# A change to a kernel

A Trainium2 kernel in raw Bass. Each change is traced through the code before it is run; then its result is given, and at the end why.

## The inputs

From the reference program:

~~~python
D_MODEL = 1024
BATCH = 1
SEQ = 128
DEPTH = 2
DEC_BATCH = 1
DEC_SEQ = 512
PAST_LEN = 128
GRID_W = 64
EPS = 1e-6
ML_HEADS = 4
ML_DIM = 64
ML_WIDTH = ML_HEADS * ML_DIM
ML_CHUNK = 128
CM_GROUPS = 4
CM_DIM = 64
CM_WIDTH = CM_GROUPS * CM_DIM
CM_CHUNK = 128
MLA_HEADS = 8
MLA_NOPE = 64
MLA_ROPE = 32
MLA_V = 64
MLA_Q_RANK = 256
MLA_KV_RANK = 256
MLA_WIDTH = MLA_HEADS * MLA_V
MLA_QBLOCK = 128
ROPE_AXIS = MLA_ROPE // 2
ROPE_THETA = 10000.0
MIX_WIDTH = ML_WIDTH + CM_WIDTH + MLA_WIDTH
IN_SPLITS = (ML_WIDTH, ML_WIDTH, ML_WIDTH, ML_WIDTH, ML_HEADS, ML_HEADS, ML_HEADS, ML_HEADS, CM_WIDTH, CM_WIDTH, MLA_Q_RANK, MLA_KV_RANK, MLA_ROPE)
IN_COLS = 4 * ML_WIDTH + 4 * ML_HEADS + 2 * CM_WIDTH + MLA_Q_RANK + MLA_KV_RANK + MLA_ROPE
PEER_HEADS = 8
PEER_NKEYS = 128
PEER_EXPERTS = PEER_NKEYS * PEER_NKEYS
PEER_DKEY = 256
PEER_TOPK = 16
PEER_TOKBLOCK = 128
kernel_name = 'hybrid_mlstm_sgu_mla_peer_diffusion_step'
~~~

The reference program's inputs, by name, type and shape:

~~~text
x_prompt: float32 [1, 128, 1024]
x_sample: float32 [1, 512, 1024]
c: float32 [1, 1024]
cache_mla_ckv: float32 [1, 2, 128, 256]
cache_mla_krope: float32 [1, 2, 128, 32]
state_mlstm_C: float32 [1, 2, 2, 4, 64, 64]
state_mlstm_n: float32 [1, 2, 2, 4, 64]
state_mlstm_m: float32 [1, 2, 2, 4]
c_ctx: float32 [1024]
norm1_g: float32 [2, 1024]
ada_w: float32 [2, 1024, 6144]
ada_b: float32 [2, 6144]
w_in: float32 [2, 1024, 2096]
mlstm_gate_b: float32 [2, 16]
cm_norm_g: float32 [2, 256]
cm_ws: float32 [2, 4, 128, 128]
cm_b: float32 [2, 4, 128]
mla_q_norm_g: float32 [2, 256]
mla_w_uq: float32 [2, 256, 768]
mla_kv_norm_g: float32 [2, 256]
mla_w_ukv: float32 [2, 256, 1024]
w_out: float32 [2, 1024, 1024]
norm2_g: float32 [2, 1024]
peer_w_q: float32 [2, 1024, 2048]
peer_subkeys: float32 [2, 2, 128, 128]
peer_u: float32 [2, 16384, 1024]
peer_v: float32 [2, 16384, 1024]
final_g: float32 [1024]
~~~

## The kernel

This version passes the check below. Parts that the changes do not touch are left out, as marked.

~~~python
import math
from contextlib import ExitStack
import numpy as np
import concourse.bass as bass
from concourse import mybir
F32 = mybir.dt.float32
F32R = mybir.dt.float32r
BF16 = mybir.dt.bfloat16
U32 = mybir.dt.uint32
ALU = mybir.AluOpType
ACT = mybir.ActivationFunctionType
AX = mybir.AxisListType
P = 128
D = 1024
KD = D // P
DEPTH = 2
NT = 5
T = NT * P
NS = 4
EPS = 1e-6
H = 4
HD = 64
AH = 8
ROPE = 32
QK = HD + ROPE
KT = NT + 1
SCALE = float(QK) ** -0.5
RH = 8
TOP = 16
SLOTS = RH * TOP
NKEYS = 128
STAIRS = ((0, 1, 16, 0), (1, 3, 8, 16), (4, 4, 4, 40), (8, 8, 1, 56))
NCAND = 64
MASKED = -1e30
# ... lines 35 to 40 stand in the diff
TD = T - TG
NB = TD // GB
RING = 6
HELD = RING - 1
COLS = 4
BODY = 8
BODIES = NKEYS // BODY
AHEAD_BLOCKS = 12
DIRECT = NKEYS - AHEAD_BLOCKS
AHEAD_PLACES = 8
ROWS_OF = [3 if i < 112 and i % 7 == 3 else 2 if i < DIRECT else 1 if i < DIRECT + 8 else 0 for i in range(NKEYS)]
EXPERTS = NKEYS * NKEYS
PASSES = ((0, 0), (0, 1), (1, 0))
MK, MV, MO, CU, CV, CQ, CKV = range(7)
CMQ, CSMALL = 7, 8
R_A, R_WK, R_WIN, R_EM = range(4)
def col(ap, n):
    return ap.unsqueeze(len(ap.shape)).to_broadcast(list(ap.shape) + [n])
class Counts:
    def __init__(self, nc):
        self.nc = nc
        self.sems = []
        self.cleared = []
    def sem(self, name):
        if self.cleared:
            return self.cleared.pop()
        s = self.nc.alloc_semaphore(name)
        self.sems.append(s)
        return s
def chain_of(eng, sem):
    count = [0]
    def link(ins):
        count[0] += 1
        ins.then_inc(sem, 1)
        eng.wait_ge(sem, count[0])
    return link
def build_program(nc, a, o):
    K = Counts(nc)
    ctx = ExitStack()
    def sb(name, shape, dt=F32, stack=ctx):
        return stack.enter_context(nc.sbuf_tensor(name, shape, dt))
    x = sb("x", [P, NT, D])
    gate2 = sb("gate2", [P, 2, D])
    modT = sb("modT", [P, 4, KD, 2])
    ident = sb("ident", [P, P])
    mod_bias = sb("mod_bias", [P, 6, KD])
    gate_cols = sb("gate_cols", [P, 2, 2, KD])
    rstd = sb("rstd", [P, 16])
    ss = sb("ss", [P, 16])
    eps_one = sb("eps_one", [P, 2])
    eps_col, one_col = eps_one[:, 0:1], eps_one[:, 1:2]
    iota = sb("iota", [P, NKEYS])
    ps = ctx.enter_context(nc.psum_tensor("ps", [P, 8, 512], F32))
    g_dram = nc.dram_tensor("g_dram", [2, 2, D], F32, kind="Internal").ap()
    c_dram = nc.dram_tensor("c_dram", [2, D], F32, kind="Internal").ap()
    ahead_dram = nc.dram_tensor("ahead_dram", [P, AHEAD_BLOCKS, TD], F32, kind="Internal").ap()
    gates_dram = nc.dram_tensor("gates_dram", [P, NKEYS // 4, NB, 4 * GB], F32, kind="Internal").ap()
    def normalise(act, dve, pe, which, n, first=lambda: None, between=lambda t: None):
        sh, sc = 2 * which, 2 * which + 1
        xn, places = n["x_n"], n["places"]
        if act is not None:
            def high(t):
                act.wait_ge(n["ta"], t + 1)
                act.wait_ge(n["td"], t + 1)
                act.activation(n["hi"](t), n["whole"](t), ACT.Copy).then_inc(n["hs"], 1)
            act.activation(rstd[:, 0:NT], ss[:, 0:NT], ACT.Sqrt, bias=eps_col[:, 0:1], scale=1.0 / D).then_inc(n["rt"], 1)
            first()
            for t in range(NT):
                c = 0 if t == 0 else 1
                act.wait_ge(n["tp"], t + 1)
                if t >= places:
                    act.wait_ge(n["ls"], t - places + 1)
                for k in range(4):
                    ins = act.activation(n["whole"](t)[:, k, :], ps[:, 4 + 2 * (t % 2), k * P:(k + 1) * P],
                                         ACT.Identity, bias=modT[:, sh, k, c:c + 1], scale=modT[:, sc, k, c:c + 1])
                ins.then_inc(n["ta"], 1)
                if t >= 1:
                    high(t - 1)
                between(t)
            high(NT - 1)
# ... lines 121 to 176 left out
    def finish_modulation(dve, link, which, norm):
        shift, scale = modT[:, 2 * which, :, :], modT[:, 2 * which + 1, :, :]
        at = 4 if which == 0 else 2
        dve.tensor_tensor(shift, shift, col(mod_bias[:, at, :], 2), ALU.add)
        link(dve.tensor_tensor(scale, scale, col(mod_bias[:, at + 1, :], 2), ALU.add))
# ... lines 182 to 196 left out
    def place(at, *tensors):
        with ExitStack() as stack:
            if at:
                sb(f"below_{tensors[0][0]}", [P, at // 4], stack=stack)
# ... lines 201 to 236 left out
    r_i, r_e, r_f = rowq[:, R_A, :], rowq[:, R_WK, :], rowq[:, R_WIN, :]
    def pj(t, c):
        if c in (MK, MO):
            return proj_a[:, t, (MK, MO).index(c), :]
        return proj_b[:, t, (MV, CU, CV, CQ, CKV).index(c), :]
# ... lines 242 to 251 left out
    with nc.Block() as block:
# ... lines 253 to 272 left out
        def _(dve):
# ... lines 274 to 278 left out
            for j in range(2 * KD):
                if j in FIRST:
                    dve.wait_ge(first_mod["slot"][FIRST.index(j)], 16)
# ... lines 282 to 315 left out
    def project(l):
        def done(c):
            return NT * (c + 1) if c < CMQ else NT * CMQ + 4 * (c - CMQ + 1)
        with nc.Block() as block:
            @block.sync
            def _(sp):
# ... lines 322 to 333 left out
                for j in range(PARTS):
# ... lines 335 to 338 left out
                    if j - MOD_SLOTS in LOW_W[:-2]:
                        load_w(LOW_W.index(j - MOD_SLOTS) + 4)
# ... lines 341 to 378 left out
            def _(act):
# ... lines 380 to 393 left out
                for c in range(9):
# ... lines 395 to 397 left out
                    for i in range(NT if c < CMQ else 4):
# ... lines 399 to 407 left out
                        if c in (CV, CQ, CKV):
                            act.wait_ge(proj_taken, n)
                            at = 3 * i + (CV, CQ, CKV).index(c)
                            act.activation(square_junk[:, :], pj(i, c), ACT.Square, accum_out=ss[:, at:at + 1]).then_inc(sq15, 1)
# ... lines 412 to 415 left out
                    if c == CKV:
                        act.activation(rstd[:, 0:15], ss[:, 0:15], ACT.Sqrt, bias=eps_col[:, 0:1], scale=1.0 / 256).then_inc(root15, 1)
# ... lines 418 to 425 left out
            def _(dve):
# ... lines 427 to 430 left out
                def part(j):
                    dve.wait_ge(mod["slot"][j % MOD_SLOTS], 16 * (j // MOD_SLOTS + 1))
                    modulate(dve, mod, c_rows, ring, junk, j)
                    if j in LOW_W:
                        c = LOW_W.index(j) + 2
# ... lines 436 to 448 left out
                dve.sem_inc(g_ready, 1)
# ... lines 450 to 473 left out
    nf_ready = K.sem("nf_ready")
    log_ready = K.sem("log_ready")
# ... lines 476 to 522 left out
    def mix(l):
# ... lines 524 to 539 left out
        with nc.Block() as block:
# ... lines 541 to 575 left out
            def _(pe):
# ... lines 577 to 610 left out
                for q in range(4):
                    for t in range(NT):
                        at = ((q % 2) * NT + t) * ROWS
                        pe.transpose(ps[:, 6 + q // 2, at:at + ROWS], rowq[:, q, t * P:(t + 1) * P], ident[0:ROWS, 0:ROWS])
# ... lines 615 to 642 left out
                def back(n):
# ... lines 644 to 656 left out
                    if s < NT - 1:
                        for m in range(H):
                            hp, hh = m // 2, m % 2
                            h = hh * 2 + hp
                            at = (H + hh) * (HD + 1)
                            pe.matmul(ps[hp * HD:(hp + 1) * HD, 6, at:at + HD + 1],
# ... lines 663 to 704 left out
                def turn(n):
                    h, t = units[n]
                    pe.wait_ge(p_ready, n + 1)
                    if n >= 1:
                        pe.wait_ge(pt_taken, n)
                    for i in range(len(keys(t)[2])):
                        ins = pe.transpose(ps[:, 2 + i // 4, (i % 4) * P:(i % 4 + 1) * P], prob[:, n % 2, i * P:(i + 1) * P], ident[:, :])
                    ins.then_inc(pt_psum, 1)
# ... lines 713 to 716 left out
                        pe.wait_ge(o_taken, n if n <= SHARED else n - 1)
                    tiles = keys(t)[2]
                    for i, kt in enumerate(tiles):
                        ins = pe.matmul(ps[:, out_bank(n), 0:HD], probT[:, n % 2, i * P:(i + 1) * P], val[:, kt, h * HD:(h + 1) * HD],
                                        start=(i == 0), stop=(i == len(tiles) - 1))
                    ins.then_inc(o_psum, 1)
                lead(0)
                key_products(0)
                key_products(1)
                middle(0)
                key_products(2)
                key_products(3)
                back(0)
                lead(1)
                pe.wait_ge(k_act, AH // 2)
                pe.wait_ge(kr_ready, 1)
                pe.wait_ge(q_turned, AH // 2)
                value_products(0)
                value_products(1)
                middle(1)
                scores(0)
                value_products(2)
                value_products(3)
                back(1)
                lead(2)
                value_products(4)
                value_products(5)
                middle(2)
                pe.wait_ge(v_dve, KT)
                turn(0)
                scores(1)
                back(2)
                lead(3)
                attend(0)
                for n in range(1, SHARED):
                    turn(n)
                    scores(n + 1)
                    m = AHEAD + (n - 1) // 2
                    if n % 2 == 1:
                        middle(m)
                    else:
                        back(m)
                        if m + 1 < STEPS:
                            lead(m + 1)
                    attend(n)
                for n in range(SHARED, UNITS):
                    if n + 1 < UNITS:
                        scores(n + 1)
                    turn(n)
                    if n > SHARED:
                        attend(n - 1)
                attend(UNITS - 1)
                pe.wait_ge(o_taken, UNITS)
                pe.wait_ge(ml_done, NT)
                for t in range(NT):
                    if t >= 2:
                        pe.wait_ge(mt_low, t - 1)
                    for k in range(KD):
                        ins = pe.transpose(ps[:, 2 * (t % 2) + k // 4, (k % 4) * P:(k % 4 + 1) * P], mixed[:, t, k * P:(k + 1) * P], ident[:, :])
                    ins.then_inc(mt_psum, 1)
                for c in range(4):
                    pe.wait_ge(wout_split, c + 1)
                    for t in range(NT):
                        n = c * NT + t
                        if c == 0:
                            pe.wait_ge(mt_low, t + 1)
                        if n >= 4:
                            pe.wait_ge(y_taken, n - 3)
                        for k in range(KD):
                            for i, (ml, wl) in enumerate(PASSES):
                                ins = pe.matmul(ps[:, 4 + n % 4, 0:256], (mix_hi, mix_lo)[ml][:, k, t * P:(t + 1) * P],
                                                (wout_hi, wout_lo)[wl][:, c % 2, k, :],
                                                start=(k == 0 and i == 0), stop=(k == KD - 1 and i == 2))
                        ins.then_inc(y_psum, 1)
            @block.scalar
            def _(act):
                for t in range(NT):
                    ins = act.activation(v1[:, t, :, 0:HD], pj(t, MV).rearrange("p (h e) -> p h e", h=H), ACT.Copy)
                ins.then_inc(v1_ready, 1)
                for t in range(NT):
# ... lines 797 to 806 stand in the diff
                    kt = 0 if t == 0 else t + 1
                    act.activation(cqT[:, :, t * P:(t + 1) * P], ps[:, 4 + t % 2, 0:2 * P].rearrange("p (a b) -> p a b", a=2), ACT.Copy)
# ... lines 809 to 814 stand in the diff
                    act.activation(qT[:, h, P:T], ps[:, b, :], ACT.Copy)
                    act.activation(qT[0:QK, h, 0:P], ps[0:QK, b + 1, 0:P], ACT.Copy).then_inc(q_act, 1)
                act.wait_ge(rows_in, 1)
                act.activation(rowq[:, 1:4, :], rowq[:, 1:4, :], ACT.Exp).then_inc(rows_exp, 1)
                act.activation(r_dec[:, :], r_dec[:, :], ACT.Exp).then_inc(rows_exp, 1)
                act.wait_ge(cols_taken, 1)
                act.wait_ge(early_out, 48)
                act.wait_ge(sgu_taken, 1)
                def weights(n):
                    s, d, t = place_of(n)
                    act.wait_ge(w_psum, n + 1)
                    if n >= 2:
                        act.wait_ge(sw_ready, n - 1)
                    for m in range(H):
                        h = (m % 2) * 2 + m // 2
                        ins = act.activation(wT[:, d, m * P:(m + 1) * P], ps[:, 5, m * P:(m + 1) * P], ACT.Exp,
                                             bias=cols[:, R_A * NT + t, 32 * d + h:32 * d + h + 1])
                    ins.then_inc(w_exp, 1)
                def exponentials(n):
                    h, t = units[n]
                    lo, hi, _ = keys(t)
                    act.wait_ge(max_ready, n + 1)
                    if n >= 2:
                        act.wait_ge(pt_psum, n - 1)
                    b = score_bank(n)
                    act.activation(prob[:, n % 2, 0:hi - lo],
                                   ps[:, b:b + 2, :].rearrange("p a b -> p (a b)")[:, 0:hi - lo], ACT.Exp,
                                   bias=amax[:, n % 4, 1:2], scale=SCALE, accum_out=amax[:, n % 4, 2:3]).then_inc(p_ready, 1)
                weights(0)
                for g in range(AH // 2):
                    b = 2 * (g % 2)
                    act.wait_ge(k_psum, g + 1)
                    for i in range(2):
                        part = slice(i * HD, (i + 1) * HD)
                        act.activation(kT[0:HD, 2 * g + i, 0:512], ps[part, b, :], ACT.Copy)
                        ins = act.activation(kT[0:HD, 2 * g + i, 512:768], ps[part, b + 1, 0:256], ACT.Copy)
                    ins.then_inc(k_act, 1)
                weights(1)
                act.wait_ge(q_turned, AH // 2)
                exponentials(0)
                weights(2)
                exponentials(1)
                weights(3)
                for n in range(1, SHARED):
                    exponentials(n + 1)
                    m = AHEAD + (n - 1) // 2
                    if n % 2 == 0 and m + 1 < STEPS:
                        weights(m + 1)
                for n in range(SHARED + 1, UNITS):
                    exponentials(n)
                def high_wout(c):
                    act.wait_ge(wout_slot[c % 2], 16 * (c // 2 + 1))
                    if c >= 2:
                        act.wait_ge(y_psum, NT * (c - 1))
                    act.activation(wout_hi[:, c % 2, :, :], wout[c % 2], ACT.Copy).then_inc(wout_high, 1)
                act.wait_ge(o_taken, UNITS)
                act.wait_ge(ml_done, NT)
                high_wout(0)
                for t in range(NT):
                    act.wait_ge(mt_psum, t + 1)
                    act.activation(mix_hi[:, :, t * P:(t + 1) * P], turned_mix(t), ACT.Copy).then_inc(mt_high, 1)
                high_wout(1)
                high_wout(2)
                high_wout(3)
                for t in range(NT):
                    for c in range(4):
                        act.wait_ge(x_mixed[c], t + 1)
                    squares(act, c_squares, t, t, mixed[:, 0, :])
            @block.gpsimd
            def _(pool):
                for c in range(4):
                    pool.wait_ge(wout_high, c + 1)
                    pool.tensor_tensor(wout_lo[:, c % 2, :, :], wout[c % 2], wout_hi[:, c % 2, :, :],
                                       ALU.subtract).then_inc(wout_split, 1)
            @block.vector
            def _(dve):
                link = chain_of(dve, b_chain)
                dve.memset(v1[:, :, :, HD:HD + 1], 1.0).then_inc(v1_ready, 1)
                dve.memset(cn[:, :, 0, :, :], 0.0)
                dve.memset(r_b[:, :], 0.0)
# ... lines 895 to 909 left out
                dve.scalar_tensor_tensor(r_e[:, :], r_f[:, :], -1.0, r_f[:, :], ALU.mult, ALU.min).then_inc(nf_ready, 1)
# ... lines 911 to 916 left out
                dve.wait_ge(log_ready, 2)
                link(dve.scalar_tensor_tensor(r_f[:, :], r_f[:, :], 0.0, r_e[:, :], ALU.min, ALU.subtract))
# ... lines 919 to 946 left out
                dve.sem_inc(rows_in, 1)
# ... lines 948 to 954 left out
                for h in range(0, AH, 2):
# ... lines 956 to 961 left out
                    dve.sem_inc(q_turned, 1)
# ... lines 963 to 966 left out
                dve.sem_inc(cols_taken, 1)
# ... lines 968 to 981 left out
                def taken(n):
# ... lines 983 to 987 left out
                    dve.sem_inc(nd_taken, 1)
                    if s < NT - 1:
                        to = 5 if s == 0 else s + 1
                        for m in range(H):
# ... lines 992 to 994 left out
                            at = (H + hh) * (HD + 1)
                            ins = dve.scalar_tensor_tensor(cn[part, d, to, hh, :], cn[part, d, s, hh, :],
                                                           dec[part, d * H + h, t:t + 1],
                                                           ps[part, 6, at:at + HD + 1], ALU.mult, ALU.add)
# ... lines 999 to 1060 left out
                for n in range(SHARED, UNITS):
# ... lines 1062 to 1067 left out
                    if 0 <= t < NT and n % 2 == 1:
                        link(dve.tensor_tensor(mixed[:, t, 0:256], mixed[:, t, 0:256], bwd[:, t, :], ALU.add))
                        link(dve.tensor_tensor(mixed[:, t, 0:256], mixed[:, t, 0:256], proj_a[:, t, 1, :], ALU.mult))
                        dve.sem_inc(ml_done, 1)
# ... lines 1072 to 1077 left out
                for c in range(4):
                    for t in range(NT):
# ... lines 1080 to 1083 left out
                        dve.sem_inc(y_taken, 1)
# ... lines 1085 to 1126 left out
    index = topv_flat[:, NT * SLOTS:NT * SLOTS + TG].rearrange("p (t s) -> p t s", t=GT)
# ... lines 1128 to 1130 left out
    held_rows = sb("held_rows", [P, HELD, 2, D], stack=s75)
# ... lines 1132 to 1192 left out
    def retrieve(l):
        with nc.Block() as block:
# ... lines 1195 to 1275 left out
            def _(act):
# ... lines 1277 to 1298 left out
                for n in range(AHEAD_BLOCKS):
# ... lines 1300 to 1305 left out
                    if n == 6:
                        act.wait_ge(gate_in, 1)
                        act.activation(best[:, :, :, :], best[:, :, :, :], ACT.Exp).then_inc(gate_exp, 1)
# ... lines 1309 to 1313 left out
            def _(dve):
# ... lines 1315 to 1338 left out
                def pairs(h):
# ... lines 1340 to 1343 left out
                    dve.sem_inc(cand_used, 1)
                for j in range(2 * RH):
# ... lines 1346 to 1351 left out
                    dve.sem_inc(sc_taken, 1)
# ... lines 1353 to 1363 left out
                dve.sem_inc(gate_in, 1)
# ... lines 1365 to 1382 left out
                flat = posf[:, :, :, :].rearrange("p a t s -> p (a t) s")
                for r in range(TOP):
                    dve.tensor_scalar(hot_at(r), flat, float(r), None, ALU.is_equal).then_inc(hot_ready, 1)
                for r in range(TOP):
                    at = hot_at(r).rearrange("p n (s h) -> p n s h", h=RH)
                    dve.wait_ge(hot_ready, r + 1)
                    dve.tensor_tensor(at, at, topf[:, :, :, r, :].rearrange("p a t h -> p (a t) h").unsqueeze(2).to_broadcast([P, 2 * NT, TOP, RH]),
                                      ALU.mult).then_inc(hot_times, 1)
                dve.wait_ge(gate_exp, 1)
                link(dve.tensor_reduce(gsum[:, 0, :, :].rearrange("p t h -> p (t h)"),
                                       best[:, :, :, :].rearrange("p t h s -> p (t h) s"), AX.X, ALU.add))
                link(dve.reciprocal(gsum[:, 1, :, :], gsum[:, 0, :, :]))
                link(dve.tensor_tensor(shares.rearrange("p t (s h) -> p t h s", h=RH), best[:, :, :, :],
                                       col(gsum[:, 1, :, :], TOP), ALU.mult))
                dve.sem_inc(gate_done, 1)
                dve.tensor_copy(gates[:, :, :], shares[:, 0:GT, :])
                dve.wait_ge(hot_times, TOP)
                link(dve.tensor_tensor(hot_low[:, :, :, :], hot_low[:, :, :, :], hot_high[:, :, :, :], ALU.add))
                for n in (4, 2):
                    link(dve.tensor_tensor(hot_low[:, 0:n, :, :], hot_low[:, 0:n, :, :], hot_low[:, n:2 * n, :, :], ALU.add))
                dve.tensor_tensor(keysel.rearrange("p h t s -> p (h t) s"), hot_low[:, 0, :, :], hot_low[:, 1, :, :], ALU.add).then_inc(picked_keys, 1)
                dve.wait_ge(picked_keys, 1)
                dve.wait_ge(d_load, 32)
                link(dve.scalar_tensor_tensor(index, keysel[:, 0, 0:GT, :], float(NKEYS), keysel[:, 1, 0:GT, :], ALU.mult, ALU.add))
                dve.tensor_scalar(chosen[:, :, :], index, base[:, 0:1], None, ALU.add)
            @block.gpsimd
            def _(pool):
                def low_wq(j):
                    pool.wait_ge(wq_high, j + 1)
                    pool.tensor_tensor(wq_lo[:, j % 2, :, :], wq[:, 1 - j // 4 % 2, :, (j % 4) * P:(j % 4 + 1) * P],
                                       wq_hi[:, j % 2, :, :], ALU.subtract).then_inc(wq_split, 1)
                for s in mixer_sems:
                    pool.sem_clear(s)
                for j in range(3):
                    low_wq(j)
                for h in range(RH):
                    for j in range(2 * h + 3, min(2 * h + 5, 2 * RH)):
                        low_wq(j)
                    pool.wait_ge(sc_taken, 2 * h + 2)
                    if h >= 2:
                        pool.wait_ge(cand_used, h - 1)
                    for i, ni, nj, at in STAIRS:
                        ins = pool.tensor_tensor(cand[:, h % 2, :, at:at + ni * nj].rearrange("p t (i j) -> p t i j", j=nj),
                                                 col(topv[:, :, h, 0, i:i + ni], nj),
                                                 topv[:, :, h, 1, 0:nj].unsqueeze(2).to_broadcast([P, NT, ni, nj]), ALU.add)
                    ins.then_inc(cand_ready, 1)
    ahead, = place(75808, ("ahead", [P, AHEAD_PLACES, TD], F32))
    u_in = [K.sem(f"u_in{i}") for i in range(2)]
    row_in = [K.sem(f"row_in{i}") for i in range(RING)]
    staged = K.sem("staged")
    hots_ready = K.sem("hots_ready")
    hots_pool = K.sem("hots_pool")
    hots_act = K.sem("hots_act")
    far = K.sem("far")
    pool_quads = K.sem("pool_quads")
    hots_used = K.sem("hots_used")
    gm_taken = K.sem("gm_taken")
    gm_stored = [K.sem(f"gm_stored{i}") for i in range(2)]
    def picked(n):
        return held_rows[:, n % RING, :, :] if n % RING < HELD else last_row[:, :, :]
    def spare(i):
        return held_rows[:, i // 2, i % 2, :]
    def gather(pool, n):
        pool.indirect_dma_start(picked(n).rearrange("p a d -> p (a d)"), None, a["uv_rows"],
                                bass.IndirectOffsetOnAxis(ap=chosen[:, n % GT, n // GT:n // GT + 1], axis=0)
                                ).then_inc(row_in[n % RING], 16)
    def gate_matrices(l):
        quads = GB // 4
        turns = NB // 2
        with nc.Block() as block:
            @block.sync
            def _(sp):
                for j in range(2):
                    sp.dma_start(u_raw[:, 2 * j:2 * j + 2, :, :], a["u"][l, j]).then_inc(u_in[j], 16)
                with sp.Fori(0, turns) as i:
                    for b in range(2):
                        sp.wait_ge(gm_taken, i * (2 * quads) + (b + 1) * quads + 8)
                        sp.dma_start(gates_dram[:, :, bass.ds(i * 2 + b, 1), :].rearrange("p q b n -> p (q b) n"),
                                     gmat[:, 1 - b, :, :].rearrange("p (q k) t -> p q (k t)", k=4)).then_inc(gm_stored[b], 16)
                sp.wait_ge(gm_stored[0], 16 * turns + 16)
# ... lines 1463 to 1469 stand in the diff
                        s = q % HOTS
# ... lines 1471 to 1477 stand in the diff
                        ins.then_inc(hots_ready, 1)
# ... lines 1479 to 1497 stand in the diff
                with pe.Fori(0, turns) as i:
                    for q in range(2 * quads):
                        s = q % HOTS
                        pe.wait_ge(hots_ready, i * (2 * quads) + q + 1)
                        pe.wait_ge(hots_pool, i * (2 * quads) + q + 1)
                        pe.wait_ge(hots_act, i * (2 * quads) + q + 1)
                        pe.wait_ge(gm_taken, i * (2 * quads) + q + 1)
                        for r in range(4):
                            ins = pe.matmul(ps[:, q % 8, r * P:(r + 1) * P], hot2[:, s, r, :], hot1[:, s, r, :], start=True, stop=True)
                        ins.then_inc(hots_used, 1)
            @block.scalar
            def _(act):
                act.sem_inc(gm_taken, 8)
                act.sem_inc(gm_stored[0], 16)
                act.sem_inc(gm_stored[1], 16)
                with act.Fori(0, turns) as i:
                    def gather(n):
                        b, q = n // quads, n % quads
                        if q == 0:
                            act.wait_ge(gm_stored[b], i * 16 + 16)
                        act.wait_ge(hots_used, i * (2 * quads) + n + 1 + HOTS)
                        act.activation(gmat[:, 1 - b, :, q * 4:(q + 1) * 4], ps[:, n % 8, :].rearrange("p (t k) -> p k t", t=4),
                                       ACT.Copy).then_inc(gm_taken, 1)
                    act.wait_ge(staged, i + 2)
                    for q in range(2 * quads):
                        row = hot2[:, q % HOTS, 3, :]
                        act.wait_ge(hots_used, i * (2 * quads) + q + 1)
                        act.activation(row, iota[:, :], ACT.Square, bias=stage[:, 1, q * 4 + 3:q * 4 + 4], scale=-1.0).then_inc(far, 1)
                        if q >= 2:
                            gather(q - 2)
                        act.wait_ge(far, i * (2 * quads) + q + 1)
                        act.activation(row, row, ACT.Relu, bias=one_col[:, 0:1], scale=-1.0).then_inc(hots_act, 1)
                    gather(2 * quads - 2)
                    gather(2 * quads - 1)
    K.cleared = list(mixer_sems)
    v_in = [K.sem(f"v_in{i}") for i in range(2)]
    g_in = [K.sem(f"g_in{i}") for i in range(2)]
    u_high = K.sem("u_high")
    u_split = K.sem("u_split")
    v_high = K.sem("v_high")
    v_split = K.sem("v_split")
    hid_psum = K.sem("hid_psum")
    hid_act = K.sem("hid_act")
    gated = K.sem("gated")
    a_high = K.sem("a_high")
    a_ready = K.sem("a_ready")
    out_psum = K.sem("out_psum")
    row_used = K.sem("row_used")
    dot_ready = K.sem("dot_ready")
    ahead_back = [K.sem(f"ahead_back{i}") for i in range(2)]
    dot_act = K.sem("dot_act")
    share_ready = K.sem("share_ready")
    f_chain = K.sem("f_chain")
    x_done = K.sem("x_done")
    f_squares = K.sem("f_squares")
    out_tile = K.sem("out_tile")
    w_first = K.sem("w_first")
    late_sems = u_in + row_in + gm_stored + [g_load] + [
        s for s in mixer_sems if s not in K.cleared] + K.sems[K.sems.index(gm_stored[1]) + 1:]
    early_sems = [s for s in K.sems if s not in late_sems and s not in mixer_sems]
    ROWS_IN_ALL = GT * SLOTS
    def rows_of(i):
        at = sum(ROWS_OF[:i])
        return range(at, at + ROWS_OF[i])
    def experts(l):
        with nc.Block() as block:
            @block.sync
            def _(sp):
                def load_u(g, b):
                    sp.wait_ge(u_split, g * BODY + b - 2)
                    sp.dma_start(u_raw[:, b % 4:b % 4 + 2, :, :], a["u"][l, g * (BODY // 2) + b // 2]).then_inc(u_in[b // 2 % 2], 16)
                def load_v(g, b):
                    if b >= 4 or not isinstance(g, int):
                        sp.wait_ge(v_split, g * BODY + b - 2)
                    sp.dma_start(v_raw[:, b % 4:b % 4 + 2, :], a["v"][l, g * (BODY // 2) + b // 2]).then_inc(v_in[b // 2 % 2], 16)
                def load_g(g, q):
                    if q >= 2:
                        sp.wait_ge(gated, g * BODY + 4 * q - 4)
                    sp.dma_start(gt[:, q % 2, :, :, :].rearrange("p b k t -> p (b k t)"),
                                 gates_dram[:, bass.ds(g * (BODY // 4) + q, 1), :, :].rearrange("p q b n -> p (q b n)")
                                 ).then_inc(g_in[q % 2], 16)
                def load_ahead(n):
                    if n < AHEAD_PLACES // 4:
                        sp.wait_ge(u_split, DIRECT)
                    else:
                        sp.wait_ge(gated, DIRECT + 4 * n - AHEAD_PLACES + 4)
                    at = 4 * n % AHEAD_PLACES
                    sp.dma_start(ahead[:, at:at + 4, :], ahead_dram[:, 4 * n:4 * n + 4, :]).then_inc(ahead_back[n % 2], 16)
                def body(g):
                    for b in range(BODY):
                        if b % 2 == 1:
                            load_u(g, b + 3)
                            load_v(g, b + 3)
# ... lines 1591 to 1597 left out
                with sp.Fori(0, BODIES - 2) as i:
# ... lines 1599 to 1614 left out
            def _(pe):
                pe.sem_inc(hid_psum, 2)
                pe.sem_inc(out_psum, 4)
# ... lines 1618 to 1626 left out
                def outputs(g, b, first=False, last=False):
                    pe.wait_ge(v_split, g * BODY + b + 1)
                    pe.wait_ge(a_ready, g * BODY + b + 1)
                    for t in range(NT - GT):
                        for n, (al, vl) in enumerate(PASSES):
                            for half in range(2):
                                ins = pe.matmul(ps[:, 2 + 2 * t + half, :], (a_hi, a_lo)[al][:, b % 4, t * P:(t + 1) * P],
                                                (v_hi, v_lo)[vl][:, b % 2, half * 512:(half + 1) * 512],
                                                start=(first and n == 0), stop=(last and n == 2))
                        if last:
                            ins.then_inc(out_tile, 1)
                    if not last:
# ... lines 1639 to 1646 left out
                with pe.Fori(1, BODIES - 2) as i:
                    body(i)
                for i in range(NKEYS - 2 * BODY, NKEYS):
                    if i + 2 < DIRECT:
                        hidden(0, i + 2)
                    outputs(0, i, last=i == NKEYS - 1)
# ... lines 1653 to 1700 left out
            def _(pool):
                gather(pool, HELD)
                for j in range(SLOTS):
                    for n in range(RING + GT * j, min(RING + GT * (j + 1), ROWS_IN_ALL)):
                        pool.wait_ge(row_used, n - RING + 1)
                        gather(pool, n)
# ... lines 1707 to 1709 left out
            def _(dve):
# ... lines 1711 to 1718 left out
                def gate(g, b):
# ... lines 1720 to 1729 left out
                    to, hidden = (at.rearrange("p (b t) -> p b t", t=GB) for at in (to, hidden))
# ... lines 1731 to 1750 left out
                def add_tile(t):
# ... lines 1752 to 1755 left out
                    else:
                        add = spare(t % 2)
                        dve.wait_ge(out_tile, t - GT + 1)
                        at = 2 + 2 * (t - GT)
                        link(dve.tensor_tensor(add, ps[:, at:at + 2, :].rearrange("p a b -> p (a b)"), which, ALU.mult))
# ... lines 1761 to 1787 left out
    with nc.Fori(0, DEPTH) as l:
# ... lines 1789 to 1795 left out
    with nc.Block() as block:
# ... lines 1797 to 1804 left out
        def _(act):
            act.activation(rstd[:, 0:NT], ss[:, 0:NT], ACT.Sqrt, bias=eps_col[:, 0:1], scale=1.0 / D).then_inc(f_sq, 1)
# ... lines 1807 to 1844 left out
def lay_out(x_prompt, x_sample, c, cache_mla_ckv, cache_mla_krope, state_mlstm_C, state_mlstm_n, state_mlstm_m,
# ... lines 1846 to 1854 left out
    for at, gates, keys in ((0, (0, 8), kr), (QK, (4, 12), kr[..., ROPE_SWAP])):
        for d in range(2):
            w_small[..., at + 32 * d:at + 32 * d + H] = g[..., gates[d]:gates[d] + H]
        w_small[..., at + HD:at + QK] = keys
# ... lines 1859 to 1910 left out
~~~

## The check

Each version is built for the chip and then run in the instruction-level simulator with its race detector on. The run must end, and the outputs must be finite and agree with the reference within bounds. A version can fail by a data race, a semaphore race, a deadlock, NaN or inf, wrong values, a read of memory that it has not written, or a refusal by the build. The simulator fills memory that was never written with NaN and refuses most reads of bytes that still belong to an earlier tile.

## Change 1, to the kernel above

~~~diff
--- before.py
+++ after.py
@@ -35,6 +35,7 @@
 ROWS = 36
 GB = 64
 HOTS = 4
+FETCH_AT = (3, 9, 15, 21, 27)
 HALF = T // 2
 GT = 2
 TG = GT * P
@@ -797,10 +798,6 @@
                     act.wait_ge(kq_psum, t + 1)
                     act.activation(mkT[:, :, t * P:(t + 1) * P], ps[:, 6 + t % 2, 0:2 * P].rearrange("p (a b) -> p a b", a=2),
                                    ACT.Copy).then_inc(kq_taken, 1)
-                act.wait_ge(nf_ready, 1)
-                act.activation(r_e[:, :], r_e[:, :], ACT.Exp).then_inc(log_ready, 1)
-                act.wait_ge(log_ready, 1)
-                act.activation(r_e[:, :], r_e[:, :], ACT.Ln, bias=1.0).then_inc(log_ready, 1)
                 act.wait_ge(b_load, 16 * 9)
                 for t in range(NT):
                     act.wait_ge(lat_psum, t + 1)
@@ -809,6 +806,10 @@
                     act.activation(ckvT[:, :, kt * P:(kt + 1) * P],
                                    ps[:, 4 + t % 2, 2 * P:4 * P].rearrange("p (a b) -> p a b", a=2),
                                    ACT.Copy).then_inc(lat_taken, 1)
+                act.wait_ge(nf_ready, 1)
+                act.activation(r_e[:, :], r_e[:, :], ACT.Exp).then_inc(log_ready, 1)
+                act.wait_ge(log_ready, 1)
+                act.activation(r_e[:, :], r_e[:, :], ACT.Ln, bias=1.0).then_inc(log_ready, 1)
                 for h in range(AH):
                     b = 2 * (h % 2)
                     act.wait_ge(q_psum, h + 1)
@@ -1463,7 +1464,7 @@
             @block.vector
             def _(dve):
                 dve.sem_inc(staged, 1)
-                with dve.Fori(0, turns) as i:
+                def turn(i, last=False):
                     dve.tensor_copy(stage[:, :, :], slots[:, :, bass.ds(i * (2 * GB), 2 * GB)]).then_inc(staged, 1)
                     dve.wait_ge(staged, i + 2)
                     for q in range(2 * quads):
@@ -1471,7 +1472,7 @@
                         dve.wait_ge(hots_used, i * (2 * quads) + q + 1)
                         for r in range(4):
                             n = q * 4 + r
-                            if r == 0:
+                            if r == 0 or last and q in FETCH_AT and r < 3:
                                 dve.tensor_scalar(hot2[:, s, r, :], iota[:, :], stage[:, 1, n:n + 1], None, ALU.is_equal)
                             ins = dve.tensor_scalar(hot1[:, s, r, :], iota[:, :], stage[:, 0, n:n + 1], stage[:, 2, n:n + 1],
                                                     ALU.is_equal, ALU.mult)
@@ -1479,19 +1480,27 @@
                     dve.wait_ge(hots_ready, i * (2 * quads) + 2 * quads)
                     dve.wait_ge(hots_pool, i * (2 * quads) + 2 * quads)
                     dve.wait_ge(hots_act, i * (2 * quads) + 2 * quads)
+                with dve.Fori(0, turns - 1) as i:
+                    turn(i)
+                turn(turns - 1, last=True)
             @block.gpsimd
             def _(pool):
-                for n in range(HELD):
-                    gather(pool, n)
-                with pool.Fori(0, turns) as i:
+                def turn(i, last=False):
                     pool.wait_ge(staged, i + 2)
                     for q in range(2 * quads):
+                        if last and q in FETCH_AT:
+                            gather(pool, FETCH_AT.index(q))
+                            pool.sem_inc(hots_pool, 1)
+                            continue
                         pool.wait_ge(hots_used, i * (2 * quads) + q + 1)
                         pool.sem_inc(pool_quads, 1)
                         for r in range(1, 3):
                             n = q * 4 + r
                             ins = pool.tensor_scalar(hot2[:, q % HOTS, r, :], iota[:, :], stage[:, 1, n:n + 1], None, ALU.is_equal)
                         ins.then_inc(hots_pool, 1)
+                with pool.Fori(0, turns - 1) as i:
+                    turn(i)
+                turn(turns - 1, last=True)
             @block.tensor
             def _(pe):
                 pe.sem_inc(hots_used, HOTS)
~~~

### Trace

1. Hunks in order.
   - Constants: `FETCH_AT = (3, 9, 15, 21, 27)` is new.
   - ACT stream of `mix`, removal: the Exp/Ln pair on `r_e` (`nf_ready`, `log_ready`) leaves its place before `b_load`.
   - ACT stream of `mix`, insertion: the same four lines stand after the latent loop (`lat_psum`, `lat_taken`, banks 4 and 5) and before the `q_psum` loop.
   - DVE stream of `gate_matrices`: the loop body becomes `turn(i, last)`. Two trips run in `Fori` and one is unrolled.
   - DVE condition: in the last turn, at fetch quads, DVE also writes `hot2` rows 1 and 2.
   - Pool stream: the five `gather` calls move from the front into the last turn. At a fetch quad Pool gathers, does `pool.sem_inc(hots_pool, 1)` and continues.

2. Sizes. T = 640 and TG = 256, so TD = 384; GB = 64 gives NB = 6 and turns = 3. `quads` is 16, so a turn has 32 quads. `Fori(0, turns - 1)` covers i = 0 and 1, and the unrolled call has i = 2. The `stage` copy then takes `bass.ds(256, 128)`, ending at 384, inside TD. HELD = 5 matches the five entries of `FETCH_AT`, so `gather` runs for n = 0..4. Counts close.

3. ACT move in `mix`. Does anything before the latent loop need the logarithm? DVE does `dve.wait_ge(log_ready, 2)` and then continues in its order. ACT now reaches the pair only after `act.wait_ge(lat_psum, t + 1)` for t = 0..4. A cycle would need PE's latent products to wait on DVE work that follows `log_ready`. Those PE lines (577 to 610) and most DVE lines around the wait are left out, so no cycle is visible and none can be excluded. In the printed lines, `rows_in` and the `rowq` Exp still follow the pair on ACT, and `r_e` is still written by DVE before `nf_ready`. The internal wait `log_ready >= 1` between Exp and Ln moves with them. No printed line gives a fault.

4. DVE's extra writes. At i = 2, q = 3, s = 3, DVE writes `hot2[:, 3, 0..2, :]`. It first waits `hots_used >= 64 + 4 = 68`. PE starts with `pe.sem_inc(hots_used, HOTS)`, which is 4, and 64 matmul groups precede this turn, so 68 means group 63 has finished. Group 63 is q = 31 of turn 1, slot 31 % 4 = 3, the previous user of slot 3. The read is over, and PE had waited for Pool's earlier write of those rows before that read. The operands are `iota` and `stage[:, 1, n:n + 1]`, already used by DVE for row 0. Row 3 stays with ACT. `hots_ready` is attached to the final r = 3 instruction on DVE, whose queue is strict FIFO, so it stands for rows 1 and 2 too. This closes.

5. Operands of the moved gathers. `gather(pool, 0..4)` reads `chosen` and writes `held_rows` places 0..4, each incrementing its own `row_in[n]` by 16. Inside the block's printed lines nothing else touches `held_rows`. `chosen` is written in `retrieve`, before this block. Each `row_in` gets the same 16 once. The name `gather` inside ACT is a local function and does not reach Pool's scope. This closes.

6. `pool_quads`. It is now incremented 91 times instead of 96. No wait on it stands in the printed `gate_matrices`, which is printed in full together with the diff. Uses in left-out lines are not visible. No finding.

7. Count of `hots_pool`. Pool gives one increment per quad either way: 27 from instructions and 5 from `sem_inc` in the last turn. The total after it is 96, which is what DVE's closing wait `i * 32 + 32` needs at i = 2. The total agrees, so there is no hang from a missing count.

8. Does each value of `hots_pool` still mean what PE takes it to mean? PE waits `hots_pool >= i * 32 + q + 1`. For i = 2, q = 2 that is 67, meant to say that Pool has finished `hot2[:, 2, 1..2, :]`. Pool's stream around it is:
   - q = 2: `pool.wait_ge(hots_used, 67)`, two `tensor_scalar` instructions, the second with `ins.then_inc(hots_pool, 1)`.
   - q = 3: `gather(pool, 0)`, then `pool.sem_inc(hots_pool, 1)`, with no wait on any semaphore in between.

   The increment for q = 2 comes at completion of an engine instruction. The increment for q = 3 is a bare semaphore operation. The Trainium skill's PSUM page states that semaphore operations are sequencer-only, and that the sequencer waits only for earlier instructions to be dispatched, not completed. So the bare increment may land while the q = 2 `tensor_scalar` is still running.

9. Values by hand. After q = 1 of the last turn completes, `hots_pool` is 66. Pool dispatches the two q = 2 instructions, issues the gather and increments: 67. PE's wait for 67 is now met by the wrong increment. Its other waits for q = 2 are `hots_ready >= 67` (DVE rows), `hots_act >= 67` (ACT row 3) and `gm_taken`. None covers Pool's rows 1 and 2 in slot 2. PE would then read `hot2[:, 2, 1..2, :]` beside Pool's write.

10. Can the gather supply the order? Its only increment goes to `row_in[0]`, and nothing waits for that here. The GPSIMD page says completion gates only whatever waits on an instruction's semaphore and does not hold back the next Pool instruction. No printed wait closes the gap. Whether the gather's descriptor generation in the simulator in fact delays the `sem_inc` past the earlier instruction is timing, not a stated order.

11. Comparison with other bare increments. `dve.sem_inc(gate_done, 1)` and `dve.sem_inc(ml_done, 1)` follow a `link`, which waits for completion of the producer. `act.sem_inc(gm_taken, 8)`, `pe.sem_inc(hots_used, HOTS)` and `dve.sem_inc(staged, 1)` precede all engine work on their semaphore. The new `hots_pool` increment has neither form: it shares a semaphore with a completion increment possibly in flight. The same pattern recurs at q = 9, 15, 21 and 27.

12. The other direction. At q = 3 Pool no longer waits for `hots_used`, so 68 may arrive early. PE's q = 3 group still waits `hots_ready >= 68`, which covers DVE's rows 0..2. Pool's next writes at q = 4 wait `hots_used >= 69`, meaning group 64, slot 0, is over. Only the preceding quad is exposed.

13. Weighing. The ACT move cannot be settled from the printed lines. Indices, totals and buffer reuse close. The `hots_pool` increments do not: PE's wait for 67 can be met either by the completion of quad 2 or by the bare increment of quad 3. A race detector would meet this as a semaphore race at the first fetch quad of the last turn, ahead of any data race it enables. The remaining doubt is whether the simulator orders a bare increment behind earlier Pool work. The forecast is a semaphore race.

Verdict before the run: it fails with a semaphore race (chance of passing: 36 in 100).

### Result

The version failed with a semaphore race.

~~~text
SemaphoreRace: PE (I-9095) waits for semaphore $236 hots_pool >= 65, which can be met by Pool (I-8955) (incremented it to 65) and also by Pool (I-8967) (incremented it to 68): on hardware the wait may pass after either.
~~~

## Trying a fix

Step 8 found this fault. I-8967, raising `hots_pool` to 68, is Pool's bare increment at q = 3; PE's wait for 65 is quad 0's, rightly met by I-8955. Pool must see 64 + q completions on `hots_pool` before each bare increment.

~~~diff
--- before.py
+++ after.py
@@ -1491,4 +1491,5 @@
                         if last and q in FETCH_AT:
                             gather(pool, FETCH_AT.index(q))
+                            pool.wait_ge(hots_pool, i * (2 * quads) + q)
                             pool.sem_inc(hots_pool, 1)
                             continue
~~~

Each quad gives one increment, so the new waits ask for 67, 73, 79, 85 and 91, all supplied by earlier Pool work; they cannot deadlock. Each bare increment now follows every increment that PE's earlier waits count, and later Pool instructions are issued after it. The total stays 96 and no space is added. What remains is a second fault hidden by the first, in left-out uses of these semaphores or in the moved logarithm, which seems less likely. Chance of passing: 85 in 100.

The patched version passed the check.

The run confirms that a Pool wait before each bare increment cures the race; the patched version was not run on a chip. The gathers still precede the wait. Given up is overlap: Pool holds its next quad until earlier quads complete. "64 + q completions" is exact only at q = 3, since later counts include earlier bare increments. A wait before `gather` would order the increment too. No run tested the ACT move alone.

## Why change 1 failed

The Trainium skill's PSUM page gives the deciding rule: the sequencer waits only for dispatch, so a sequencer-only increment signals no completion of its engine's earlier work unless a wait or a drain before it covers that work. Before the change every `hots_pool` increment, at what are now fetch quads too, was attached to a `tensor_scalar` and came at its completion, in Pool's order. By that page a chip can be harmed too: PE may read unfinished `hot2` rows 1 and 2.

The trace in hindsight. Step 8 decided it, and the patched version bears it out.

Step 12 is false in "Only the preceding quad is exposed": at the first fetch quad, quads 0, 1 and 2 all are. Pool's waits of 65, 66 and 67 on `hots_used` are met by earlier groups plus the initial 4, so none needs a matmul of this turn. The reported wait is quad 0's, not the 67 of steps 8, 9 and 13.

The result settles the doubt in steps 10 and 13: the checker does not order the bare increment behind earlier Pool work. Step 3 rested on left-out lines; the patched version keeps the ACT move and passed, so that move does not fail the check.

To carry over. When an engine skips work but keeps a semaphore's count with a bare `sem_inc`, check whether earlier increments of that semaphore attached to instructions can still be in flight, and how many earlier waits the bare one could meet.
